# A change to a kernel

A Trainium2 kernel in raw Bass. Each change is traced through the code before it is run; then its result is given, and at the end why.

## The inputs

From the reference program:

~~~python
D_MODEL = 1024
BATCH = 1
SEQ = 512
DEPTH = 2
HEAD_DIM = 64
N_Q_HEADS = 8
N_KV_HEADS = 2
GQA_GROUP = N_Q_HEADS // N_KV_HEADS
WINDOW = 128
ROPE_THETA = 10000.0
RET_HEADS = 4
RET_QK_DIM = 128
RET_V_DIM = 2 * RET_QK_DIM
RET_CHUNK = 128
RET_THETA = 10000.0
D_FF = 4 * D_MODEL
EPS = 1e-6
ATT_Q = N_Q_HEADS * HEAD_DIM
ATT_KV = N_KV_HEADS * HEAD_DIM
RET_QK = RET_HEADS * RET_QK_DIM
RET_V = RET_HEADS * RET_V_DIM
SPLIT_SIZES = (ATT_Q, ATT_KV, ATT_KV, RET_QK, RET_QK, RET_V, RET_V, D_MODEL, D_MODEL)
W_IN = sum(SPLIT_SIZES)
SPLIT_POINTS = tuple(int(v) for v in np.cumsum(SPLIT_SIZES)[:-1])
GRID_W = 64
CTX_LEN = 256
D_MIX = D_MODEL
D_MLSTM = D_MIX // 2
D_NA = D_MIX - D_MLSTM
H_MLSTM = D_MLSTM // HEAD_DIM
H_NA = D_NA // HEAD_DIM
N_GATE = 4 * H_MLSTM
D_IN = 4 * D_MLSTM + 3 * D_NA + N_GATE
MLSTM_CHUNK = 64
NA_ROWS_MAX = 8
NA_COLS = 16
D_FF_2 = 4 * D_MODEL
N_MOD = 6
ROPE_BASE = 10000.0
F_BIAS_LO = 3.0
F_BIAS_HI = 6.0
_drawn_inputs = setup_inputs
def setup_inputs(seed=0):
    out = dict(first_inputs(seed))
    for name, value in second_inputs(seed + 1).items():
        if name != "x":
            out[name + "_2"] = value
    return out
def setup_inputs(seed=0):
    import zlib
    import numpy as np
    out = dict(_drawn_inputs(seed))
    spreads = {}
    factors = {'sinks': 6.938,
     'norm1_g_2': 5.777,
     'mlstm_norm_g_2': 8.0,
     'rpb_2': 8.0,
     'norm2_g_2': 4.381,
     'final_g_2': 2.844}
    for name, (base, spread) in spreads.items():
        noise = np.random.default_rng([zlib.crc32(name.encode()), seed]).standard_normal(out[name].shape)
        drawn = base * np.exp(spread * noise) if base else spread * noise
        out[name] = jnp.asarray(drawn.astype(out[name].dtype))
    for name, factor in factors.items():
        out[name] = (out[name] * factor).astype(out[name].dtype)
    return out
~~~

## The kernel

This version passes the check below. Parts that the changes do not touch are left out, as marked.

~~~python
P = 128
D_MODEL, SEQ, DEPTH = 1024, 512, 2
KT = D_MODEL // P
HALF_KT = KT // 2
TT = SEQ // P
D_FF = 4 * D_MODEL
QUARTERS = D_FF // D_MODEL
EPS = 1e-6
HEAD = 64
WINDOW = 128
ATT_HEADS, ATT_GROUPS = 8, 2
ATT_Q, ATT_KV = 512, 128
RET_HEADS, RET_QK, RET_V = 4, 128, 256
CTX = 256
ALL = CTX + SEQ
# ... lines 16 to 21 stand in the diff
MASKED = -1e30
IN_1 = 48
# ... lines 24 to 50 left out
    at = np.cumsum([0, ATT_Q, ATT_KV, ATT_KV, RET_HEADS * RET_QK, RET_HEADS * RET_QK,
                    RET_HEADS * RET_V, RET_HEADS * RET_V, D_MODEL])
# ... lines 53 to 65 left out
        rows = np.concatenate(pair)
# ... lines 67 to 121 left out
def hybrid_then_dit(nc, dram, out):
# ... lines 123 to 125 left out
    F, R = mybir.dt.float32, mybir.dt.float32r
    ALU, ACT, AX = mybir.AluOpType, mybir.ActivationFunctionType, mybir.AxisListType
    ds = bass.ds
    KB = 1024
    BASE = 16512
    def sb(name, at, shape, dt=F):
        return nc.alloc_sbuf_tensor_at(name, [P, *shape], dt, offset=BASE + int(at))
# ... lines 133 to 138 left out
    CONST = 112 * KB
    c0 = sb("c0", CONST, [3 * P])
    ident, ones, swap_half = c0[:, 0:P], c0[:, P:2 * P], c0[:, 2 * P:3 * P]
# ... lines 142 to 151 left out
    SMALL = VECS + 4 * N_VEC + 24
# ... lines 153 to 158 left out
    tiny = sb("tiny", SMALL + 1088, [2, 16])
    DYN = 135 * KB
# ... lines 161 to 198 left out
    causal = [c2[:, 2 * SEQ:2 * SEQ + P], c2[:, 2 * SEQ + P:2 * SEQ + 2 * P]]
    col_mask = c2[:, 2 * SEQ + 2 * P:C2]
    GATE = CONST + 1536 + 4 * C2
# ... lines 202 to 215 left out
    qn = sb("qn", DYN, [4, ALL])
    kn = sb("kn", DYN + 12 * KB, [4, ALL])
    yn_hi = sb("yn_hi", DYN, [4, ALL], R)
    yn_lo = sb("yn_lo", DYN + 12 * KB, [4, ALL], R)
    vn = sb("vn", DYN + 24 * KB, [ST, H2 * HEAD])
# ... lines 221 to 229 stand in the diff
    qm = sb("qm", 0, [4, ALL])
    km = sb("km", 12 * KB, [4, ALL])
    om = sb("om", OM, [4, ALL])
    hs = sb("hs", DYN + 24 * KB, [ST, H2, HEAD])
# ... lines 234 to 250 left out
    with ctx:
        ps = ctx.enter_context(nc.psum_tensor("ps", [P, 8, SEQ], F))
# ... lines 253 to 260 left out
        bank_read = [sem(f"bank_read{j}") for j in range(RING)]
# ... lines 262 to 283 left out
        units = [(n, g, i) for n in range(TT) for g in range(ATT_GROUPS) for i in range(2)]
        cx_loaded, c2_loaded, xf_done, spilled, reloaded = sem("cx_loaded"), sem("c2_loaded"), sem("xf_done"), sem("spilled"), sem("reloaded")
        mod_ready, gain_ready = sem("mod_ready"), sem("gain_ready")
        z_ready, zrot_ready, ztok_ready, rope_part, rope_2 = sem("z_ready"), sem("zrot_ready"), sem("ztok_ready"), sem("rope_part"), sem("rope_2")
        om_half = sem("om_half")
        bias_loaded = [sem(f"bias_loaded{j}") for j in range(2)]
        bias_ready = sem("bias_ready")
        ns_ready, nsx_done, nsc_done, nmx_done, nneg_ready = sem("ns_ready"), sem("nsx_done"), sem("nsc_done"), sem("nmx_done"), sem("nneg_ready")
        nexp_done, nrec_done, np_ready, npt_ready = sem("nexp_done"), sem("nrec_done"), sem("np_ready"), sem("npt_ready")
        npt_copied, npv_ready, nhi_ready, nlo_ready = sem("npt_copied"), sem("npv_ready"), sem("nhi_ready"), sem("nlo_ready")
# ... lines 294 to 300 left out
        G_VN, G_GATE, G_QM, G_VM, G_OM, G_OUT2, G_UP = 2, 3, 4, 6, 7, 8, 10
        START_2 = DEPTH * G1
# ... lines 303 to 322 stand in the diff
            return list(range(t, CT)) if t < CT else list(range(CT)) + list(range(t, ST))
        def gw_layout(first):
            at, runs, where = 0, [[] for _ in range(ST)], {}
# ... lines 326 to 363 left out
        def _(pe):
# ... lines 365 to 433 left out
                def scores(u):
                    n, g, i = units[u]
                    rows = slice(g * HEAD, (g + 1) * HEAD)
                    keys = slice(max(n - 1, 0) * P, (n + 1) * P)
                    wide = keys.stop - keys.start
                    for e in range(2):
                        last = nc.tensor.matmul(ps[:, 4 + u % 2, e * 2 * P:e * 2 * P + wide], aq[rows, 2 * i + e, n * P:(n + 1) * P],
                                                ak[rows, keys], start=True, stop=True)
                    last.then_inc(sc_ready, 1)
                def weighted(u):
                    n, g, i = units[u]
                    pe.wait_ge(pt_copied, l * N_ATT + (u + 1))
                    if u >= 1:
                        pe.wait_ge(olo_ready, l * N_ATT + u)
                    first = 0 if n else 1
                    for b in range(first, 2):
                        last = nc.tensor.matmul(ps[g * HEAD:(g + 1) * HEAD, 7, 0:2 * P],
                                                av[:, n - 1 + b, g * HEAD:(g + 1) * HEAD], pt_sb[:, u % 2, b, :, :],
                                                start=(b == first), stop=(b == 1))
                    last.then_inc(pv_ready, 1)
# ... lines 454 to 584 left out
            def chunk_2(g, j, hi, lo, need_ctx=True, pads=0, norm=None):
                arrive(g, j, pads)
                for k in range(KT):
                    if norm is not None:
                        pe.wait_ge(hlo_ready, norm * KT + k + 1)
                    last = blocks_2(j, k, hi(k), lo(k), need_ctx)
                last.then_inc(chunk_used, 1 + pads)
            def normed(g, j, need_ctx=True, pads=0, norm=None):
                chunk_2(g, j, lambda k: c_hi[:, k, :], lambda k: c_lo[:, k, :], need_ctx, pads, norm)
            def to_tokens(j, n, x_bank, c_bank):
                pe.wait_ge(z_ready, n + 1)
                for t in range(ST):
                    bank = ps[:, c_bank, t * P:(t + 1) * P] if t < CT else ps[:, x_bank, (t - CT) * P:(t - CT + 1) * P]
# ... lines 598 to 639 stand in the diff
                    if a == 0:
                        pe.wait_ge(lo_ready, g * RING + j + 1)
# ... lines 642 to 655 stand in the diff
                        pe.wait_ge(z_ready, nz + c + 1)
                        nc.tensor.matmul(ps[:, c % 2, :], swap_half, zm[:, c % 2, X], start=True, stop=True).then_inc(zrot_ready, 1)
# ... lines 658 to 684 stand in the diff
                runs, where = gw_layout(first)
                pe.wait_ge(gate_a, L * 3 + 3)
                for t in range(ST):
                    bank = ps[:, 0, t * P:(t + 1) * P] if t < TT else ps[:, 1, (t - TT) * P:(t - TT + 1) * P]
# ... lines 689 to 691 left out
                def scores(h):
                    rows = slice(h % 2 * HEAD, h % 2 * HEAD + HEAD)
                    for s in range(ST):
                        n = h * ST + s
                        b = 2 * (n % 2)
                        t0 = max(first, CT if s >= CT else 0)
                        if s == 0 and h >= 2 and h % 2 == 0:
                            pe.wait_ge(head_done, L * H2 + h - 1)
                        if n >= 2:
                            pe.wait_ge(mg_ready, L * N_UNITS + (n - 1))
                        key = km[rows, h // 2, s * P:(s + 1) * P]
                        nc.tensor.matmul(ps[:, b, t0 * P:SEQ], key, qm[rows, h // 2, t0 * P:SEQ], start=True, stop=True)
                        nc.tensor.matmul(ps[:, b + 1, 0:ALL - SEQ], key, qm[rows, h // 2, SEQ:ALL],
                                         start=True, stop=True).then_inc(ms_ready, 1)
# ... lines 706 to 741 left out
                for f in range(4):
                    for t in range(first, ST):
                        bank = ps[:, 2 * f + 1, t * P:(t + 1) * P] if t < CT else ps[:, 2 * f, (t - CT) * P:(t - CT + 1) * P]
# ... lines 745 to 747 left out
            for L in range(DEPTH):
                need_ctx = L + 1 < DEPTH
                first = 0 if need_ctx else CT
                g0 = START_2 + L * G2
# ... lines 752 to 761 stand in the diff
                        to_tokens(j - 1, nz + j - 1, j - 1, 4 + j - 1)
                to_tokens(3, nz + 3, 3, 7)
                normed(g0 + G_GATE, 0, pads=3)
                for j in range(RING):
# ... lines 766 to 772 stand in the diff
                pe.wait_ge(ylo_ready, L * 4 + 4)
                y_hi = lambda k: ym_hi[:, k, :] if k < 4 else yn_hi[:, k - 4, :]
                y_lo = lambda k: ym_lo[:, k, :] if k < 4 else yn_lo[:, k - 4, :]
                with pe.Fori(0, 2) as i:
# ... lines 777 to 793 left out
        def _(act):
# ... lines 795 to 847 left out
                def take(c):
                    g, j = g0 + (G_RET + c // RING), c % RING
                    act.wait_ge(chunk_used, g * RING + (j + 1))
                    if c >= 2:
                        act.wait_ge(bank_read[(j + 2) % RING], g + (3 if j >= 2 else 2))
                    nc.scalar.activation(stage[:, c % 2, :], ps[:, j, :], ACT.Copy).then_inc(rz_ready, 1)
                    split(g, j)
# ... lines 855 to 946 left out
            def square_2(k, first, read=None):
# ... lines 948 to 951 left out
                nc.scalar.activation(squares_2[k][:, X], x[:, k, :], ACT.Square).then_inc(sq_ready, 1)
            def norm_2(n, first, m, L, col):
                act.wait_ge(sq_used, n + 1)
                nc.scalar.activation(rms[:, 0, first:ST], ps[:, 4, first:ST], ACT.Sqrt, bias=eps[:, 0:1], scale=1.0 / D_MODEL).then_inc(std_ready, 1)
                if m is None:
                    return
                for k in range(KT):
                    act.wait_ge(hf_ready, m * KT + (k + 1))
                    at = L * ADA + col + k
                    if first == 0:
                        nc.scalar.activation(c_hi[:, k, C], hf_2[:, k % 2, C], ACT.Identity, bias=mod[:, 1, at:at + 1])
                    nc.scalar.activation(c_hi[:, k, X], hf_2[:, k % 2, X], ACT.Identity, bias=mod[:, 0, at:at + 1]).then_inc(hhi_ready, 1)
# ... lines 964 to 1032 stand in the diff
                f = slice(64, P)
                act.wait_ge(gate_v, L * 9 + 2)
                nc.scalar.activation(cum_f[f, :], cum_f[f, :], ACT.Exp).then_inc(gate_a, 1)
                act.wait_ge(gate_a, L * 3 + 1)
                nc.scalar.activation(cum_f[f, :], cum_f[f, :], ACT.Ln, bias=ones[f, 0:1]).then_inc(gate_a, 1)
            def gate_rows_end(L):
# ... lines 1039 to 1041 left out
                nc.scalar.activation(key_w[64:P, :], key_w[64:P, :], ACT.Exp, scale=-1.0).then_inc(gate_a, 1)
            def mlstm(L, first):
                runs, where = gw_layout(first)
                last_row = first * P
                def load_maxima(h):
                    act.dma_start(m_row[:, h % 2, :, :], m_spill[:, h, :].rearrange("d (o t) -> o d t", o=1).broadcast_to([P, 2, ALL])).then_inc(m_loaded[h % 2], 16)
# ... lines 1048 to 1096 left out
            act.dma_start(cx[:, :, :], dram["ctx"]).then_inc(cx_loaded, 16)
            act.wait_ge(ada_used, DEPTH * (ADA // 3) + 1)
# ... lines 1099 to 1102 left out
            for L in range(DEPTH):
# ... lines 1104 to 1106 left out
                norm_2(FIRST_MOD + 1 + 2 * L, 0, FIRST_MOD + 2 * L, L, 0)
                act.wait_ge(hlo_ready, (FIRST_MOD + 2 * L + 1) * KT)
                act.dma_start(x_spill, x[:, :, :]).then_inc(spilled, 16)
                act.dma_start(cx_spill, cx[:, :, :]).then_inc(spilled, 16)
# ... lines 1111 to 1123 stand in the diff
                    split(g0 + G_GATE, j)
                neighborhood(L, need_ctx, g0)
                gate_rows(L)
                gate_rows_end(L)
# ... lines 1128 to 1134 stand in the diff
                for k in range(KT):
                    split(g0 + G_OUT2 + k // RING, k % RING)
# ... lines 1137 to 1140 left out
                lo = first * P
# ... lines 1142 to 1166 left out
        def _(dve):
# ... lines 1168 to 1185 left out
                def lower(k):
                    dve.wait_ge(hhi_ready, n * KT + (k + 1))
                    nc.vector.tensor_tensor(h_lo[:, k, :], tmp[:, k % 2, :], h_hi[:, k, :].bitcast(F), ALU.subtract).then_inc(hlo_ready, 1)
# ... lines 1189 to 1226 left out
                def normalised(u):
                    wide = 2 * P if units[u][0] else P
                    c = tiny[:, u % 2, :]
                    dve.wait_ge(exp_done, l * N_ATT + (u + 1))
                    nc.vector.tensor_tensor(c[:, 8:10], c[:, 4:6], c[:, 6:8], ALU.add).then_inc(den_done, 1)
                    dve.wait_ge(den_done, l * (2 * N_ATT) + (2 * u + 1))
                    nc.vector.reciprocal(c[:, 10:12], c[:, 8:10]).then_inc(den_done, 1)
                    dve.wait_ge(den_done, l * (2 * N_ATT) + (2 * u + 2))
                    for e in range(2):
                        last = nc.vector.tensor_scalar(p_sb[:, u % 2, e, 0:wide], p_sb[:, u % 2, e, 0:wide], c[:, 10 + e:11 + e], None, ALU.mult)
                    last.then_inc(p_ready, 1)
# ... lines 1238 to 1413 left out
                def lower(k):
                    dve.wait_ge(hhi_ready, m * KT + (k + 1))
                    at = L * ADA + col + k
                    for part, stream, v, bank in parts:
                        last = nc.vector.scalar_tensor_tensor(c_lo[:, k, part], hf_2[:, k % 2, part], mod[:, v, at:at + 1],
                                                              c_hi[:, k, part].bitcast(F), ALU.add, ALU.subtract)
                    last.then_inc(hlo_ready, 1)
# ... lines 1421 to 1441 left out
            def gate_sums(L):
                fw, bw, both, f = slice(0, 32), slice(32, 64), slice(0, 64), slice(64, P)
                back_c = (bw, slice(CTX - 1, None, -1))
                def scans(dst, first_op, second_op, one, src, step):
                    n = CTX
                    nc.vector.tensor_tensor_scan(dst[fw, :], one(fw, ALL), src[fw, :], 0.0, first_op, second_op)
                    nc.vector.tensor_tensor_scan(dst[bw, C][:, ::-1], one(bw, n), src[bw, C][:, ::-1], 0.0, first_op, second_op).then_inc(gate_v, 1)
                    dve.wait_ge(gate_v, L * 9 + step)
                    nc.vector.tensor_tensor_scan(dst[bw, X][:, ::-1], one(bw, SEQ), src[bw, X][:, ::-1], dst[bw, 0:1], first_op, second_op).then_inc(gate_v, 1)
                    dve.wait_ge(gate_v, L * 9 + step + 1)
                dve.wait_ge(gate_a, L * 3 + 2)
                nc.vector.scalar_tensor_tensor(run_m[both, :], gates[f, :], 0.0, cum_f[f, :], ALU.min, ALU.subtract).then_inc(gate_v, 1)
                dve.wait_ge(gate_v, L * 9 + 3)
                scans(cum_f, ALU.mult, ALU.add, lambda rows, n: ones[rows, 0:1].broadcast_to([32, n]), run_m, 4)
                nc.vector.tensor_tensor(key_w[both, :], gates[both, :], cum_f[both, :], ALU.subtract).then_inc(gate_v, 1)
                dve.wait_ge(gate_v, L * 9 + 6)
                same = {ALL: lambda r: key_w[r, :], CTX: lambda r: key_w[r, C][:, ::-1], SEQ: lambda r: key_w[r, X][:, ::-1]}
# ... lines 1459 to 1477 stand in the diff
                        tokens(j, L * 8 + 4 + j, [vm[:, s, 2 * j:2 * j + 2, 0:HEAD] for s in (slice(0, CT), slice(CT, ST))], c % 2, 2)
                        return
                    dve.wait_ge(z_ready, L * 16 + 5 + c)
                    if n:
                        dve.wait_ge(rope_2, n)
                    nc.vector.tensor_tensor(rope_a[:, :], zm[:, j % 2, X], rope_cos, ALU.mult).then_inc(rope_part, 1)
                    dve.wait_ge(zrot_ready, n + 1)
                    nc.vector.tensor_tensor(rope_b[:, :], ps[:, c % 2, :], rope_sin, ALU.mult).then_inc(bank_read[j], 1)
                    dve.wait_ge(rope_part, n + 1)
# ... lines 1487 to 1521 stand in the diff
                runs, where = gw_layout(first)
# ... lines 1523 to 1532 left out
                def scored(h, a=0, b=ST):
                    for s in range(a, b):
# ... lines 1535 to 1537 left out
                        bank = 2 * (n % 2)
# ... lines 1539 to 1599 left out
                def lower(f):
                    dve.wait_ge(yhi_ready, L * 4 + (f + 1))
                    nc.vector.tensor_tensor(ym_lo[:, f, lo:ALL], yu[:, f, lo:ALL], ym_hi[:, f, lo:ALL].bitcast(F), ALU.subtract).then_inc(ylo_ready, 1)
# ... lines 1603 to 1627 left out
            for L in range(DEPTH):
# ... lines 1629 to 1637 left out
                nc.vector.tensor_scalar(gates[:, X], ps[:, 0, :], b, None, ALU.add).then_inc(bank_read[0], 1)
                dve.wait_ge(bank_read[0], g0 + G_GATE + 3)
                neighborhood(L, need_ctx, g0)
                gate_rows(L)
# ... lines 1642 to 1648 stand in the diff
                    for j in range(RING):
                        add_to_stream(g0 + i + G_OUT2, j, i * 4 + j, L * ADA + 2 * KT, need_ctx)
                modulated(FIRST_MOD + 2 + 2 * L, first, FIRST_MOD + 2 * L + 1, L, V_N2, 3 * KT)
                lo = first * P
                with dve.Fori(0, QUARTERS) as q:
                    with dve.Fori(0, 2) as i:
                        g = g0 + q * 4 + i + G_UP
                        def hidden_lower_2(j):
                            done = q * KT + i * 4 + ((DEPTH + L) * N_MLP + j + 1)
                            dve.wait_ge(uhi_ready, done)
                            one = (slice(None), ds(i * 4 + j, 1), slice(lo, ALL))
                            nc.vector.tensor_tensor(u2_lo[one].rearrange("p o t -> p (o t)"), hf_2[:, j % 2, lo:ALL],
                                                    u2_hi[one].rearrange("p o t -> p (o t)").bitcast(F), ALU.subtract).then_inc(ulo_ready, 1)
# ... lines 1662 to 1669 left out
                        dve.wait_ge(ulo_ready, q * KT + i * 4 + ((DEPTH + L) * N_MLP + RING))
# ... lines 1671 to 1675 left out
def constants_2():
    import numpy as np
    f = np.float32
    p = np.arange(P)
    pos = np.arange(SEQ)
    inv = f(10000.0) ** (-np.arange(16, dtype=f) / f(16))
    d = p % 32
# ... lines 1683 to 1699 stand in the diff
    for g in range(4):
        out[32 * g:32 * g + H2] = b[:, g * H2:(g + 1) * H2].T
# ... lines 1702 to 1727 left out
    dram = {n: nc.dram_tensor(f"in_{n}", list(a.shape), mybir.dt.float32, kind="ExternalInput").ap() for n, a in arrays.items()}
# ... lines 1729 to 1733 left out
~~~

## The check

Each version is built for the chip and then run in the instruction-level simulator with its race detector on. The run must end, and the outputs must be finite and agree with the reference within bounds. A version can fail by a data race, a semaphore race, a deadlock, NaN or inf, wrong values, a read of memory that it has not written, or a refusal by the build. The simulator fills memory that was never written with NaN and refuses most reads of bytes that still belong to an earlier tile.

## Change 1, to the kernel above

~~~diff
--- before.py
+++ after.py
@@ -16,6 +16,7 @@
 ST = ALL // P
 CT = CTX // P
 GRID_W, GRID_ROWS, NA_COLS, NA_ROWS = 64, 8, 16, 8
+NA_KEYS = 2 * P
 H2 = 8
 NMOD = 6
 RING, RAW = 4, 2
@@ -221,9 +222,9 @@
     vm = sb("vm", DYN + 36 * KB, [ST, H2, HEAD + 1])
     OM = DYN + 36 * KB + 4 * ST * H2 * (HEAD + 1)
     AFTER = OM + 12 * KB
-    bias = sb("bias", OM + 10 * KB, [2, (2 * NA_ROWS - 2) * GRID_W])
-    sn = sb("sn", GATE + 3 * KB, [3, ALL])
-    pn = sb("pn", OM + 17 * KB, [2, ALL])
+    bias = sb("bias", OM + 10 * KB, [2, 2, 2 * NA_KEYS])
+    sn = sb("sn", GATE + 3 * KB, [2, 2, NA_KEYS + CTX])
+    pn = sb("pn", OM + 18 * KB, [2, NA_KEYS + CTX])
     zm = sb("zm", OM, [2, ALL])
     rope_a = sb("rope_a", OM + 6 * KB, [SEQ])
     rope_b = sb("rope_b", OM + 8 * KB, [SEQ])
@@ -303,20 +304,26 @@
         X, C = slice(CTX, ALL), slice(0, CTX)
         FIRST_MOD = 2 * DEPTH
         N_UNITS = H2 * ST
+        PAIR_UNITS = H2 // 2 * ST
+        N_X = H2 // 2 * TT
         def natt_units(need_ctx):
-            return [(h, c, t) for c, n in ((0, TT), (1, CT if need_ctx else 0)) for h in range(H2) for t in range(n)]
+            return [(hp, c, t) for c, n in ((0, TT), (1, CT if need_ctx else 0)) for hp in range(H2 // 2) for t in range(n)]
         M_TILES = 12
         def place(u, need_ctx):
-            return u if need_ctx else 3 * (u // 2) + u % 2
+            return (2 if need_ctx else 3) * u + 1
         def tiles_after(u, units, need_ctx, late):
             last = [max(v for v in range(len(units)) if place(v, need_ctx) <= 4 * c + 3 + late) for c in range(M_TILES - 1)]
             return [c for c, v in enumerate(last) if v + 1 == u]
-        N_FILLS = 2 * H2 * TT + H2 * CT
-        def fills_before(u, units):
-            return sum(1 if c else 2 for h, c, t in units[:u])
         def group_end(u, units):
-            h, c, t = units[u]
-            return c * H2 + h if t + 1 == (CT if c else TT) else None
+            hp, c, t = units[u]
+            return c * (H2 // 2) + hp if t + 1 == (CT if c else TT) else None
+        def by_column(ap):
+            return ap.rearrange("p (c r) -> p r c", r=GRID_ROWS)
+        def by_row(ap):
+            return ap.rearrange("p (r c) -> p r c", c=GRID_W)
+        EDGE = NA_COLS // 2
+        def edge_queries(ap):
+            return ap.rearrange("p (a q) -> p a q", q=P // 2)[:, 0:8:7, :]
         def key_tiles(d, t):
             if d == 0:
                 return list(range(t + 1))
@@ -598,42 +605,53 @@
                     last = nc.tensor.transpose(bank, zm[:, j % 2, t * P:(t + 1) * P], ident)
                 last.then_inc(ztok_ready, 1)
             def neighborhood(L, need_ctx, g0):
-                units, base, nz = natt_units(need_ctx), L * N_UNITS, L * 16 + 4
+                units, base, nz = natt_units(need_ctx), L * PAIR_UNITS, L * 16 + 4
                 def scores(u):
-                    h, c, t = units[u]
-                    rows = slice(h % 2 * HEAD, h % 2 * HEAD + HEAD)
-                    if u >= 2:
-                        pe.wait_ge(nneg_ready, base + (u - 1))
+                    hp, c, t = units[u]
                     if u >= 1:
                         pe.wait_ge(nsc_done, base + u)
+                        pe.wait_ge(nsx_done, L * N_X + min(u, N_X))
+                    halves = [slice(0, HEAD), slice(HEAD, P)]
                     at = (0 if c else CTX) + t * P
-                    query = qn[rows, h // 2, at:at + P]
+                    queries = [qn[r, hp, at:at + P] for r in halves]
+                    if t == 0:
+                        keys = [kn[r, hp, X].rearrange("p (s k) -> p s k", k=P)[:, 0:TT:TT - 1, :] for r in halves]
+                    else:
+                        keys = [kn[r, hp, at - P:at + P] for r in halves]
                     if not c:
-                        nc.tensor.matmul(ps[:, 3 + u % 2, :], query, kn[rows, h // 2, X], start=True, stop=True)
-                    nc.tensor.matmul(ps[:, 5, 0:CTX], query, kn[rows, h // 2, C], start=True, stop=True).then_inc(ns_ready, 1)
-                def by_key(u, part):
-                    h, c, t = units[u]
-                    if part == 1 and c:
-                        return
-                    fills = fills_before(u, units) + part
+                        for e in range(2):
+                            nc.tensor.matmul(ps[:, 3 + e, 0:NA_KEYS], queries[e], keys[e], start=True, stop=True)
+                    for e in range(2):
+                        last = nc.tensor.matmul(ps[:, 3 + e, NA_KEYS:NA_KEYS + CTX], queries[e], kn[halves[e], hp, C], start=True, stop=True)
+                    last.then_inc(ns_ready, 1)
+                def by_key(u):
+                    hp, c, t = units[u]
                     pe.wait_ge(np_ready, base + (u + 1))
-                    if fills:
-                        pe.wait_ge(npt_copied, L * N_FILLS + fills)
-                    of_x = part == 0 and not c
-                    for s in range(TT if of_x else CT):
-                        at = s * P + (CTX if of_x else 0)
-                        last = nc.tensor.transpose(ps[:, 6, s * P:(s + 1) * P], sn[:, u % 3, at:at + P], ident)
+                    if u >= 1:
+                        pe.wait_ge(npt_copied, base + u)
+                    at = NA_KEYS if c else 0
+                    for e in range(2):
+                        for s in range(2 if c else 4):
+                            last = nc.tensor.transpose(ps[:, 5 + e, s * P:(s + 1) * P], sn[:, u % 2, e, at + s * P:at + (s + 1) * P], ident)
                     last.then_inc(npt_ready, 1)
                 def weighted(u):
-                    h, c, t = units[u]
-                    rows = slice(h % 2 * HEAD, h % 2 * HEAD + HEAD)
-                    pe.wait_ge(npt_copied, L * N_FILLS + fills_before(u + 1, units))
-                    if c * H2 + h >= 2 and t == 0:
-                        pe.wait_ge(nlo_ready, L * (2 * H2) + c * H2 + h - 1)
-                    keys = CT if c else ST
-                    for s in range(keys):
-                        last = nc.tensor.matmul(ps[rows, 7, t * P:(t + 1) * P], vn[:, s, h * HEAD:(h + 1) * HEAD],
-                                                pn[:, u % 2, s * P:(s + 1) * P], start=(s == 0), stop=(s == keys - 1))
+                    hp, c, t = units[u]
+                    pe.wait_ge(npt_copied, base + (u + 1))
+                    if c * (H2 // 2) + hp >= 1 and t == 0:
+                        pe.wait_ge(nlo_ready, L * H2 + c * (H2 // 2) + hp)
+                    local = [] if c else [CT, CT + TT - 1] if t == 0 else [CT + t - 1, CT + t]
+                    tiles = local + list(range(CT))
+                    for s, tile in enumerate(tiles):
+                        for e in range(2):
+                            rows = slice(e * HEAD, (e + 1) * HEAD)
+                            if c:
+                                bank = ps[rows, 7, t * P:(t + 1) * P]
+                            elif t == 0:
+                                bank = edge_queries(ps[rows, 7, :])
+                            else:
+                                bank = ps[rows, 7, t * P - P // 2:t * P + P // 2]
+                            last = nc.tensor.matmul(bank, vn[:, tile, (2 * hp + e) * HEAD:(2 * hp + e + 1) * HEAD],
+                                                    pn[:, e, s * P:(s + 1) * P], start=(s == 0), stop=(s == len(tiles) - 1))
                     last.then_inc(npv_ready, 1)
                 def parts(c, a, b):
                     g, j = g0 + G_QM + c // RING, c % RING
@@ -642,14 +660,15 @@
                         pe.wait_ge(bank_read[(j + 2) % RING], g + (3 if j >= 2 else 2))
                     if a == KT:
                         pe.wait_ge(bank_read[(j + 3) % RING], g + (3 if j >= 1 else 2))
-                    for i in range(a, b):
+                    end = 2 * KT if need_ctx or c >= RING else KT
+                    for i in range(a, min(b, end)):
                         k = i % KT
                         w = slice(k * P, (k + 1) * P)
                         part, bank = (X, ps[:, c % 2, :]) if i < KT else (C, ps[:, 2, 0:CTX])
                         nc.tensor.matmul(bank, w_hi[:, j, w], c_hi[:, k, part], start=(k == 0), stop=False)
                         nc.tensor.matmul(bank, w_hi[:, j, w], c_lo[:, k, part], start=False, stop=False)
                         last = nc.tensor.matmul(bank, w_lo[:, j, w], c_hi[:, k, part], start=False, stop=(k == KT - 1))
-                    if b == 2 * KT:
+                    if b == end:
                         last.then_inc(chunk_used, 1)
                 def finish(c):
                     if c < 2 * RING:
@@ -658,27 +677,23 @@
                     else:
                         to_tokens(c, nz + c, c % 2, 2)
                 scores(0)
-                scores(1)
                 at = {place(u, need_ctx): u for u in range(len(units))}
                 for c in range(M_TILES):
                     for q in range(4):
                         u = at.get(4 * c + q)
-                        if u is not None and u >= 1:
-                            by_key(u - 1, 1)
-                        parts(c, 4 * q, 4 * q + 2)
                         if u is not None:
-                            if u + 2 < len(units):
-                                scores(u + 2)
-                            by_key(u, 0)
-                        parts(c, 4 * q + 2, 4 * q + 4)
-                        if u is not None and u >= 1:
-                            weighted(u - 1)
+                            if u >= 1:
+                                weighted(u - 1)
+                            if u + 1 < len(units):
+                                scores(u + 1)
+                        parts(c, 4 * q, 4 * q + 4)
+                        if u is not None:
+                            by_key(u)
                         if q == 0 and c:
                             finish(c - 1)
-                by_key(len(units) - 1, 1)
                 weighted(len(units) - 1)
                 finish(M_TILES - 1)
-                pe.wait_ge(nlo_ready, L * (2 * H2) + group_end(len(units) - 1, units) + 1)
+                pe.wait_ge(nlo_ready, L * H2 + group_end(len(units) - 1, units) + 1)
                 for j in range(RING):
                     pe.wait_ge(bank_read[j], g0 + G_VM + 3)
             def mlstm(L, first):
@@ -752,10 +767,9 @@
                 nz = L * 16
                 norm_2(FIRST_MOD + 1 + 2 * L, 0, g0 - 1 if L else None)
                 pe.wait_ge(c2_loaded, 16)
-                with pe.Fori(0, G_VN) as i:
-                    normed(g0 + i, 0, norm=FIRST_MOD + 2 * L)
-                    for j in range(1, RING):
-                        normed(g0 + i, j)
+                for i in range(G_VN):
+                    for j in range(RING):
+                        normed(g0 + i, j, need_ctx or i > 0, norm=None if i or j else FIRST_MOD + 2 * L)
                 for j in range(RING):
                     normed(g0 + G_VN, j)
                     if j > 0:
@@ -766,7 +780,7 @@
                     pe.wait_ge(bank_read[j], g0 + G_GATE + 3)
                 neighborhood(L, need_ctx, g0)
                 for j in range(RING):
-                    normed(g0 + G_OM, j)
+                    normed(g0 + G_OM, j, need_ctx)
                 for j in range(RING):
                     pe.wait_ge(bank_read[j], g0 + G_OM + 3)
                 mlstm(L, first)
@@ -964,69 +978,70 @@
             def z_slot(g, j):
                 act.wait_ge(chunk_used, g * RING + (j + 1))
                 act.wait_ge(bank_read[(j + 2) % RING], g + (3 if j >= 2 else 2))
-            def copy_out(g, j, x_bank, c_bank):
+            def copy_out(g, j, x_bank, c_bank, columns=False):
                 z_slot(g, j)
                 nc.scalar.activation(zm[:, j % 2, C], ps[:, c_bank, 0:CTX], ACT.Copy)
-                nc.scalar.activation(zm[:, j % 2, X], ps[:, x_bank, :], ACT.Copy).then_inc(z_ready, 1)
+                dst, src = zm[:, j % 2, X], ps[:, x_bank, :]
+                if columns:
+                    dst, src = by_column(dst), by_row(src)
+                nc.scalar.activation(dst, src, ACT.Copy).then_inc(z_ready, 1)
                 split(g, j)
-            def load_bias(L, h):
-                act.dma_start(bias[:, h % 2, :], dram["rpb"][L, h, :, :]).then_inc(bias_loaded[h % 2], 16)
+            def load_bias(L, hp):
+                act.dma_start(bias[:, hp % 2, :, :], dram["rpb"][L, hp, :, :, :]).then_inc(bias_loaded[hp % 2], 16)
             def neighborhood(L, need_ctx, g0):
-                units, base = natt_units(need_ctx), L * N_UNITS
+                units, base = natt_units(need_ctx), L * PAIR_UNITS
                 def context_scores(u):
-                    act.wait_ge(ns_ready, base + (u + 1))
-                    if u >= 3:
-                        act.wait_ge(npt_ready, L * N_FILLS + fills_before(u - 2, units))
-                    nc.scalar.activation(sn[:, u % 3, C], ps[:, 5, 0:CTX], ACT.Copy, scale=HEAD ** -0.5).then_inc(nsc_done, 1)
-                def by_key(u, part):
-                    if part == 1 and units[u][1]:
+                    if units[u][1]:
+                        act.wait_ge(ns_ready, base + (u + 1))
+                    else:
+                        act.wait_ge(nsx_done, L * N_X + u + 1)
+                    if u >= 2:
+                        act.wait_ge(npt_ready, base + (u - 1))
+                    nc.scalar.activation(sn[:, u % 2, :, NA_KEYS:NA_KEYS + CTX], ps[:, 3:5, NA_KEYS:NA_KEYS + CTX], ACT.Copy,
+                                         scale=HEAD ** -0.5).then_inc(nsc_done, 1)
+                def by_key(u):
+                    if u >= 1:
+                        act.wait_ge(npv_ready, base + u)
+                    act.wait_ge(npt_ready, base + (u + 1))
+                    wide = CTX if units[u][1] else NA_KEYS + CTX
+                    nc.scalar.activation(pn[:, :, 0:wide], ps[:, 5:7, 0:wide], ACT.Copy).then_inc(npt_copied, 1)
+                def upper(u):
+                    hp, c, t = units[u]
+                    act.wait_ge(npv_ready, base + (u + 1))
+                    if c:
+                        nc.scalar.activation(yn_hi[:, hp, C], ps[:, 7, 0:CTX], ACT.Copy).then_inc(nhi_ready, 1)
                         return
-                    if u >= 2:
-                        act.wait_ge(npv_ready, base + (u - 1))
-                    act.wait_ge(npt_ready, L * N_FILLS + fills_before(u, units) + part + 1)
-                    if part == 0 and not units[u][1]:
-                        nc.scalar.activation(pn[:, u % 2, X], ps[:, 6, :], ACT.Copy).then_inc(npt_copied, 1)
-                        return
-                    nc.scalar.activation(pn[:, u % 2, C], ps[:, 6, 0:CTX], ACT.Copy).then_inc(npt_copied, 1)
-                def upper(u):
-                    h, c, t = units[u]
-                    rows = slice(h % 2 * HEAD, h % 2 * HEAD + HEAD)
-                    act.wait_ge(npv_ready, base + (u + 1))
-                    part = C if c else X
-                    nc.scalar.activation(yn_hi[rows, h // 2, part], ps[rows, 7, 0:part.stop - part.start], ACT.Copy).then_inc(nhi_ready, 1)
-                    if not c and h + 2 < H2:
-                        load_bias(L, h + 2)
+                    nc.scalar.activation(by_row(yn_hi[:, hp, X]), by_column(ps[:, 7, :]), ACT.Copy).then_inc(nhi_ready, 1)
+                    if hp + 2 < H2 // 2:
+                        load_bias(L, hp + 2)
                 def take(c):
                     g, j = g0 + G_QM + c // RING, c % RING
                     if c >= 2 * RING:
                         copy_out(g, j, c % 2, 2)
                         return
                     z_slot(g, j)
-                    nc.scalar.activation((qm, km)[c // RING][:, j, C], ps[:, 2, 0:CTX], ACT.Copy)
+                    if need_ctx or c >= RING:
+                        nc.scalar.activation((qm, km)[c // RING][:, j, C], ps[:, 2, 0:CTX], ACT.Copy)
                     nc.scalar.activation(zm[:, j % 2, X], ps[:, c % 2, :], ACT.Copy).then_inc(z_ready, 1)
                     split(g, j)
                 act.wait_ge(spilled, (L + 1) * 32)
-                context_scores(0)
-                for u in range(len(units)):
-                    wide = CTX if units[u][1] else ALL
-                    if u >= 2:
-                        by_key(u - 2, 1)
-                    if u >= 3 and group_end(u - 3, units) is not None:
-                        upper(u - 3)
+                for u, (hp, c, t) in enumerate(units):
+                    lo = NA_KEYS if c else 0
+                    if u >= 2 and group_end(u - 2, units) is not None:
+                        upper(u - 2)
+                    context_scores(u)
                     act.wait_ge(nneg_ready, base + (u + 1))
-                    nc.scalar.activation(sn[:, u % 3, 0:wide], sn[:, u % 3, 0:wide], ACT.Exp, bias=tiny[:, u % 2, 0:1],
-                                         accum_out=tiny[:, u % 2, 1:2]).then_inc(nexp_done, 1)
-                    if u + 1 < len(units):
-                        context_scores(u + 1)
+                    for e in range(2):
+                        last = nc.scalar.activation(sn[:, u % 2, e, lo:NA_KEYS + CTX], sn[:, u % 2, e, lo:NA_KEYS + CTX], ACT.Exp,
+                                                    bias=tiny[:, u % 2, e:e + 1], accum_out=tiny[:, u % 2, 2 + e:3 + e])
+                    last.then_inc(nexp_done, 1)
                     if u >= 1:
-                        by_key(u - 1, 0)
-                    for c in tiles_after(u, units, need_ctx, 0):
-                        take(c)
-                by_key(len(units) - 2, 1)
-                by_key(len(units) - 1, 0)
+                        by_key(u - 1)
+                    for i in tiles_after(u, units, need_ctx, 0):
+                        take(i)
+                by_key(len(units) - 1)
                 take(M_TILES - 1)
-                by_key(len(units) - 1, 1)
-                for u in range(len(units) - 3, len(units)):
+                for u in range(len(units) - 2, len(units)):
                     if group_end(u, units) is not None:
                         upper(u)
             def gate_rows(L):
@@ -1111,13 +1126,19 @@
                 for t, dst in enumerate((qn, kn)):
                     for j in range(RING):
                         act.wait_ge(chunk_used, (g0 + t) * RING + (j + 1))
-                        nc.scalar.activation(dst[:, j, C], ps[:, 4 + j, 0:CTX], ACT.Copy)
-                        nc.scalar.activation(dst[:, j, X], ps[:, j, :], ACT.Copy).then_inc(bank_read[j], 1)
+                        if need_ctx or t:
+                            nc.scalar.activation(dst[:, j, C], ps[:, 4 + j, 0:CTX], ACT.Copy)
+                        one, bank = by_column(dst[:, j, X]), by_row(ps[:, j, :])
+                        if t == 0:
+                            nc.scalar.activation(one[:, :, 0:2 * EDGE].rearrange("p r (a c) -> p r a c", a=2),
+                                                 bank.rearrange("p r (a c) -> p r a c", c=EDGE)[:, :, 0:GRID_W // EDGE:GRID_W // EDGE - 1, :], ACT.Copy)
+                            one, bank = one[:, :, 2 * EDGE:GRID_W], bank[:, :, EDGE:GRID_W - EDGE]
+                        nc.scalar.activation(one, bank, ACT.Copy).then_inc(bank_read[j], 1)
                         split(g0 + t, j)
                 load_bias(L, 0)
                 load_bias(L, 1)
                 for j in range(RING):
-                    copy_out(g0 + G_VN, j, j, 4 + j)
+                    copy_out(g0 + G_VN, j, j, 4 + j, columns=True)
                 split(g0 + G_GATE, 0)
                 for j in range(1, RING):
                     act.sem_inc(bank_read[j], 1)
@@ -1128,7 +1149,8 @@
                 act.wait_ge(bank_read[3], g0 + G_VM + 3)
                 for j in range(RING):
                     act.wait_ge(chunk_used, (g0 + G_OM) * RING + (j + 1))
-                    nc.scalar.activation(om[:, j, C], ps[:, 4 + j, 0:CTX], ACT.Tanh, scale=0.5)
+                    if need_ctx:
+                        nc.scalar.activation(om[:, j, C], ps[:, 4 + j, 0:CTX], ACT.Tanh, scale=0.5)
                     nc.scalar.activation(om[:, j, X], ps[:, j, :], ACT.Tanh, scale=0.5).then_inc(bank_read[j], 1)
                     split(g0 + G_OM, j)
                 mlstm(L, first)
@@ -1459,19 +1481,24 @@
                 scans(run_m, ALU.max, ALU.max, lambda rows, n: same[n](rows), key_w, 7)
                 nc.vector.tensor_tensor(key_w[f, :], cum_f[both, :], run_m[both, :], ALU.add).then_inc(gate_v, 1)
             def neighborhood(L, need_ctx, g0):
-                units, base = natt_units(need_ctx), L * N_UNITS
+                units, base = natt_units(need_ctx), L * PAIR_UNITS
                 def normalised(u):
-                    wide = CTX if units[u][1] else ALL
+                    lo = NA_KEYS if units[u][1] else 0
                     dve.wait_ge(nexp_done, base + (u + 1))
-                    nc.vector.reciprocal(tiny[:, u % 2, 2:3], tiny[:, u % 2, 1:2]).then_inc(nrec_done, 1)
+                    nc.vector.reciprocal(tiny[:, u % 2, 6:8], tiny[:, u % 2, 2:4]).then_inc(nrec_done, 1)
                     dve.wait_ge(nrec_done, base + (u + 1))
-                    nc.vector.tensor_scalar(sn[:, u % 3, 0:wide], sn[:, u % 3, 0:wide], tiny[:, u % 2, 2:3], None, ALU.mult).then_inc(np_ready, 1)
+                    for e in range(2):
+                        last = nc.vector.tensor_scalar(sn[:, u % 2, e, lo:NA_KEYS + CTX], sn[:, u % 2, e, lo:NA_KEYS + CTX],
+                                                       tiny[:, u % 2, 6 + e:7 + e], None, ALU.mult)
+                    last.then_inc(np_ready, 1)
                 def lower(u):
-                    h, c, t = units[u]
-                    rows, part = slice(h % 2 * HEAD, h % 2 * HEAD + HEAD), C if c else X
-                    dve.wait_ge(nhi_ready, L * (2 * H2) + group_end(u, units) + 1)
-                    nc.vector.tensor_tensor(yn_lo[rows, h // 2, part], ps[rows, 7, 0:part.stop - part.start],
-                                            yn_hi[rows, h // 2, part].bitcast(F), ALU.subtract).then_inc(nlo_ready, 1)
+                    hp, c, t = units[u]
+                    dve.wait_ge(nhi_ready, L * H2 + group_end(u, units) + 1)
+                    if c:
+                        nc.vector.tensor_tensor(yn_lo[:, hp, C], ps[:, 7, 0:CTX], yn_hi[:, hp, C].bitcast(F), ALU.subtract).then_inc(nlo_ready, 1)
+                        return
+                    nc.vector.tensor_tensor(by_row(yn_lo[:, hp, X]), by_column(ps[:, 7, :]), by_row(yn_hi[:, hp, X].bitcast(F)),
+                                            ALU.subtract).then_inc(nlo_ready, 1)
                 def take(c):
                     n, j, g = L * 8 + c, c % RING, g0 + G_QM + c // RING
                     if c >= 2 * RING:
@@ -1487,35 +1514,35 @@
                     dve.wait_ge(bank_read[j], g + 3)
                     nc.vector.tensor_tensor((qm, km)[c // RING][:, j, X], rope_a[:, :], rope_b[:, :], ALU.add).then_inc(rope_2, 1)
                 nc.vector.memset(vm[:, :, :, HEAD:HEAD + 1], 1.0)
-                for u, (h, c, t) in enumerate(units):
-                    wide = CTX if c else ALL
+                for u, (hp, c, t) in enumerate(units):
+                    lo = NA_KEYS if c else 0
                     if c == 0 and t == 0:
-                        table = bias[:, h % 2, :].rearrange("p (e k) -> p e k", k=GRID_W)
-                        dve.wait_ge(bias_loaded[h % 2], (L * 4 + h // 2 + 1) * 16)
-                        nc.vector.tensor_tensor(table, table, col_mask.rearrange("p (o k) -> p o k", o=1).broadcast_to([P, 2 * NA_ROWS - 2, GRID_W]),
-                                                ALU.add).then_inc(bias_ready, 1)
-                        dve.wait_ge(bias_ready, L * H2 + h + 1)
-                    dve.wait_ge(ns_ready, base + (u + 1))
-                    if u >= 3:
-                        dve.wait_ge(npt_ready, L * N_FILLS + fills_before(u - 2, units))
+                        dve.wait_ge(bias_loaded[hp % 2], (L * 2 + hp // 2 + 1) * 16)
+                        for e in range(2):
+                            table = bias[:, hp % 2, e, :].rearrange("p (k r) -> p k r", r=GRID_ROWS)
+                            last = nc.vector.tensor_tensor(table, table, col_mask.rearrange("p (k o) -> p k o", o=1).broadcast_to([P, GRID_W, GRID_ROWS]),
+                                                           ALU.add)
+                        last.then_inc(bias_ready, 1)
+                        dve.wait_ge(bias_ready, L * (H2 // 2) + hp + 1)
                     if not c:
-                        at = (NA_ROWS - 2 - 2 * t) * GRID_W
-                        nc.vector.scalar_tensor_tensor(sn[:, u % 3, X], ps[:, 3 + u % 2, :], HEAD ** -0.5, bias[:, h % 2, at:at + SEQ],
-                                                       ALU.mult, ALU.add).then_inc(nsx_done, 1)
-                        dve.wait_ge(nsx_done, L * (H2 * TT) + h * TT + t + 1)
-                    if u >= 1:
-                        normalised(u - 1)
+                        dve.wait_ge(ns_ready, base + (u + 1))
+                        if u >= 2:
+                            dve.wait_ge(npt_ready, base + (u - 1))
+                        at = NA_KEYS if t else 0
+                        nc.vector.scalar_tensor_tensor(sn[:, u % 2, :, 0:NA_KEYS], ps[:, 3:5, 0:NA_KEYS], HEAD ** -0.5,
+                                                       bias[:, hp % 2, :, at:at + NA_KEYS], ALU.mult, ALU.add).then_inc(nsx_done, 1)
+                        dve.wait_ge(nsx_done, L * N_X + u + 1)
                     dve.wait_ge(nsc_done, base + (u + 1))
-                    nc.vector.tensor_reduce(tiny[:, u % 2, 3:4], sn[:, u % 3, 0:wide], AX.X, ALU.max).then_inc(nmx_done, 1)
+                    nc.vector.tensor_reduce(tiny[:, u % 2, 4:6], sn[:, u % 2, :, lo:NA_KEYS + CTX], AX.X, ALU.max).then_inc(nmx_done, 1)
                     dve.wait_ge(nmx_done, base + (u + 1))
-                    nc.vector.tensor_scalar(tiny[:, u % 2, 0:1], tiny[:, u % 2, 3:4], -1.0, None, ALU.mult).then_inc(nneg_ready, 1)
-                    if u >= 3 and group_end(u - 3, units) is not None:
-                        lower(u - 3)
+                    nc.vector.tensor_scalar(tiny[:, u % 2, 0:2], tiny[:, u % 2, 4:6], -1.0, None, ALU.mult).then_inc(nneg_ready, 1)
+                    if u >= 2 and group_end(u - 2, units) is not None:
+                        lower(u - 2)
+                    normalised(u)
                     for i in tiles_after(u, units, need_ctx, 1):
                         take(i)
-                normalised(len(units) - 1)
                 take(M_TILES - 1)
-                for u in range(len(units) - 3, len(units)):
+                for u in range(len(units) - 2, len(units)):
                     if group_end(u, units) is not None:
                         lower(u)
             def mlstm(L, first):
@@ -1642,7 +1669,7 @@
                 gate_sums(L)
                 for j in range(RING):
                     dve.wait_ge(bank_read[j], g0 + G_OM + 3)
-                    nc.vector.tensor_scalar(om[:, j, :], om[:, j, :], 0.5, 0.5, ALU.mult, ALU.add).then_inc(om_half, 1)
+                    nc.vector.tensor_scalar(om[:, j, first * P:ALL], om[:, j, first * P:ALL], 0.5, 0.5, ALU.mult, ALU.add).then_inc(om_half, 1)
                 mlstm(L, first)
                 dve.wait_ge(reloaded, (L + 1) * 32)
                 with dve.Fori(0, 2) as i:
@@ -1683,17 +1710,28 @@
     ang = np.where((d < 16)[:, None], (pos // GRID_W).astype(f)[None, :], (pos % GRID_W).astype(f)[None, :]) * inv[d % 16][:, None]
     cos, sin = np.cos(ang), np.sin(ang) * np.where(p % HEAD < 32, -1, 1)[:, None]
     key, query = p[:, None], p[None, :]
-    col = p % GRID_W
-    start = np.clip(col - NA_COLS // 2, 0, GRID_W - NA_COLS)[:, None]
-    c = np.arange(GRID_W)[None, :]
-    window = np.where((c >= start) & (c < start + NA_COLS), 0.0, MASKED)
+    window = []
+    for queries, keys in grid_columns():
+        start = np.clip(queries - NA_COLS // 2, 0, GRID_W - NA_COLS)[:, None]
+        window.append(np.where((keys >= start) & (keys < start + NA_COLS), 0.0, MASKED))
     causal = [np.where(seen, 0.0, -MASKED) for seen in (key <= query, key >= query)]
-    return np.concatenate([cos, sin, *causal, window], axis=1).astype(f)
+    return np.concatenate([cos, sin, *causal, *window], axis=1).astype(f)
+def grid_columns():
+    import numpy as np
+    local = np.arange(P) // GRID_ROWS
+    edge = np.where(local < 8, local, local + GRID_W - 16)
+    near = np.concatenate([np.arange(16), np.arange(GRID_W - 16, GRID_W)])[None, :]
+    return (edge, near), (local + 8, np.arange(32)[None, :])
 def bias_tiles(rpb):
     import numpy as np
-    p, e, k = np.arange(P)[:, None, None], np.arange(1, 2 * NA_ROWS - 1)[None, :, None], np.arange(GRID_W)[None, None, :]
-    dc = np.clip(k - p % GRID_W + NA_COLS - 1, 0, 2 * NA_COLS - 2)
-    return np.ascontiguousarray(rpb[:, :, e - p // GRID_W, dc].reshape(*rpb.shape[:2], P, -1))
+    row = np.arange(GRID_ROWS)
+    dr = row[None, None, :] - (np.arange(P) % GRID_ROWS)[:, None, None] + NA_ROWS - 1
+    out = []
+    for queries, keys in grid_columns():
+        dc = np.clip(keys - queries[:, None] + NA_COLS - 1, 0, 2 * NA_COLS - 2)[:, :, None]
+        out.append(rpb[:, :, dr, dc].reshape(*rpb.shape[:2], P, -1))
+    both = np.concatenate(out, axis=3)
+    return np.ascontiguousarray(both.reshape(DEPTH, H2 // 2, 2, P, -1).transpose(0, 1, 3, 2, 4))
 def gate_columns(b):
     import numpy as np
     out = np.zeros((P, b.shape[0]), np.float32)
~~~

### Trace

1. Hunks in order.
 - `NA_KEYS = 256` is new. `bias`, `sn` and `pn` get new shapes, and `pn` a new offset.
 - Helpers: units become head pairs (hp, c, t). `place`, `group_end`, `by_column`, `by_row` and `edge_queries` are new or changed.
 - PE neighborhood: scores go to banks 3 and 4, transposes to 5 and 6, output to 7. `parts` gets `end`, and the slot order changes.
 - PE layer loop: the `Fori` is unrolled. Context blocks are skipped for q and om when `need_ctx` is false.
 - ACT: `copy_out(columns=)`, `load_bias` per pair, `context_scores`/`by_key`/`upper`, permuted `qn`/`kn` copies, `om` context skipped.
 - DVE: paired softmax, `lower`, and `om` limited to `first * P:ALL`.
 - Host: mask and bias tables in column order.

2. Space. `bias` is 2·2·512·4 = 8 KiB, OM+10..18 KiB. `pn` is 2·512·4 = 4 KiB, OM+18..22 KiB, where the old one ended at 23. `sn` is 8 KiB, was 9. Nothing grows outward. Does the bias DMA now hit OM+17..18 too early? Old `pn` had those bytes during the attention, so persistent data such as `c_hi` cannot be there. The norm temporaries are finished, since `load_bias(L, 0)` follows `chunk_used` of both q and k. The buffers near AFTER are left out, so nothing more is claimed.

3. Permutation. `qn` positions are column·8+row, with columns 0..7 and 56..63 first, then 8..55. The destination `one[:, :, 0:16]` as (a=2, c=8) has shape [P,8,2,8]. The source index `0:8:7` picks blocks 0 and 7, the same shape. `kn` and `vn` are in plain column order.
 - t=0 keys are tiles `0:4:3` = 0 and 3, columns 0..15 and 48..63. Edge queries have window start 0 or 48, so they are covered.
 - t=1: queries 8..23, starts 0..15, last key 30; keys `at-P:at+P` are columns 0..31.
 - t=3: queries 40..55, starts 32..47, keys 32..63. Covered.

4. Tables. `grid_columns` gives 32+32 = 64 mask columns, so C2 stays. `dr` is (P,1,8), `dc` (P,32,1); indexing gives (D,H,P,32,8), flattened to 256. Two of them make 512, and the transpose yields [D,4,P,2,512], as the DMA reads. `table` is [P,64,8], matching the mask broadcast. `at = NA_KEYS if t else 0` picks the right half. `dr` spans 0..14.

5. Output placement. t=0 goes to `edge_queries`: columns 0..63 and 448..511. t=1 writes 64..191, t=3 writes 320..447. The union is 512, in column order. `by_column(ps)` to `by_row(yn_hi)` restores row order. For `vn`, tiles [CT, CT+3] or [CT+t-1, CT+t] match the transposed order local then context. For c=1, `pn` columns 0..255 hold the two context tiles.

6. Written bits. The PSUM page says `first_mm` clears a bank per quadrant. In bank 7, e=0 and e=1 hold different quadrants, and each t group ends before the next starts. In banks 3 and 4 the second `start=True` clears bits only; the first product is a finished single matmul. Row tiles: e=0 only bank 3, e=1 only bank 4, so two row tiles never share a bank.

7. Banks 3 and 4 across engines. DVE reads 0:256, then `nsx_done`; ACT waits `nsx_done` L·16+u+1 before reading 256:512. Context units wait `ns_ready`. PE rewrites after both `nsc_done` base+u and `nsx_done` min(u,16). For u=20, L=0, that is 20 and 16, both reachable. Collisions are ordered away.

8. `sn` has two slots. Both writers at u wait `npt_ready` base+u-1, the transposes of u-2. Exp waits `nneg_ready`, which follows the `nsc_done` and `nsx_done` waits. `pn` is single: ACT waits `npv_ready` base+u. Banks 5 and 6: PE waits `npt_copied` base+u. `tiny` fields 0:2, 2:4, 4:6, 6:8 are disjoint. The accumulator at u is written after `nneg_ready(u)`, later on DVE than the reciprocal of u-2, which `nrec_done` closed.

9. Aliases: `yn_hi` lies on `qn`, `yn_lo` on `kn`. Does `upper` destroy live queries or keys? Group (hp, c=0) ends after its four units; it overwrites only X of hp. Context units need only C of `qn` and `kn`. A context group overwrites C of its own hp after its two units. `npv_ready` orders these behind the scores.

10. Counts. Layer 0 has 24 units and 8 groups, so bases L·24 and L·8 hold. Bias loads are two per parity per layer: `(L * 2 + hp // 2 + 1) * 16`. Reload of hp+2 follows the last `npv_ready` of hp, after its bias reads.

11. Deadlock, `need_ctx`: place = 2u+1. First trip, slot 1: scores(1), parts, by_key(0). ACT iteration 1 does exp(1), then by_key(0), so weighted(0) in slot 3 runs. `tiles_after` uses `v + 1 == u`, so `take(c)` is in iteration 2c+2 on ACT and DVE. That needs scores(2c+2), issued at slot 4c+3, and PE asks for `z_ready` at 4c+4. For c=10 that is iteration 22 of 24. Tile 11 comes after the loop, behind ACT's last `by_key`.

12. Deadlock, last layer: place = 3u+1, up to 46. Slot 4 holds unit 1: weighted(0), scores(2), by_key(1), then finish(0). ACT takes tile 0 in iteration 1 after by_key(0); DVE in iteration 2, which needs scores(2) and finish(0), both in slot 4. PE first waits for tile 0's `bank_read` at slot 6. For c=10 both take in iteration 15, whose scores came at slot 43. The group boundary, weighted(4), waits for lower(3), in DVE iteration 5; scores(5) was issued in unit 4's slot.

13. `end`: for c<4 without context, `b == 8` fires `chunk_used` once at q=1; later ranges are empty, with satisfied waits. Skipped `qm`, `qn` context: printed mlstm scores start at t0=2, token 256, and no context units exist. `om` is halved from 256; its later read is left out. The unrolled loop keeps one `norm` wait, enough in PE order.

14. Operands: `tensor_reduce` of [P,2,512] to [P,2] fits. DVE `lower` has one PSUM input. The passing `weighted` already pairs a flat output with a split moving operand. Step slices of 7 and 3 give two elements each.

15. No fault is found in the printed lines. The riskiest new access is single-buffered `pn`, closed by `act.wait_ge(npv_ready, base + u)`. Remaining doubt sits in the unseen `om` consumer and buffers near AFTER. A pass is forecast.

Verdict before the run: it passes the check (chance of passing: 85 in 100).

### Result

The version passed the check. It also gave the right result on a Trainium2 chip.

## Why change 1 passed

A near version failed with a data race:

~~~text
PsumBankConflict: PSUM bank conflict (core 0): Activation READ(ps) and the earlier DVE READ(ps) both use PSUM bank 3, partitions 0-31, and nothing orders them: the earlier instruction is DVE instruction #1149 and engine Activation is only synchronized with DVE instructions through #1145.
[cut]
~~~

From that version to this one:

~~~diff
--- before.py
+++ after.py
@@ -992,5 +992,8 @@
                 units, base = natt_units(need_ctx), L * PAIR_UNITS
                 def context_scores(u):
-                    act.wait_ge(ns_ready, base + (u + 1))
+                    if units[u][1]:
+                        act.wait_ge(ns_ready, base + (u + 1))
+                    else:
+                        act.wait_ge(nsx_done, L * N_X + u + 1)
                     if u >= 2:
                         act.wait_ge(npt_ready, base + (u - 1))
~~~

The most fragile place is score banks 3 and 4. In the old kernel the local scores went to `ps[:, 3 + u % 2, :]` and the context scores to `ps[:, 5, 0:CTX]`, so the DVE and ACT readers used different banks. The change puts both parts of each head into one bank. DVE reads `ps[:, 3:5, 0:NA_KEYS]` and ACT reads `ps[:, 3:5, NA_KEYS:NA_KEYS + CTX]`.

Disjoint columns do not help. The Trainium skill's PSUM page says two engines on one bank and quadrant collide, read against read included.

The passing version makes ACT wait `nsx_done, L * N_X + u + 1` for every local unit, an increment carried by the DVE read itself. Context units have no DVE read of these banks, so `ns_ready` is enough there. PE overwrites only after `nsc_done, base + u` and `nsx_done, L * N_X + min(u, N_X)`.

The near version had only `act.wait_ge(ns_ready, base + (u + 1))`, which PE's scores satisfy for both readers at once. Its message names an Activation READ and DVE READ #1149 in bank 3, partitions 0-31, with ACT synchronized only through #1145. These are likely `context_scores` and the `scalar_tensor_tensor` of a local unit. The page's measured collisions say this could harm a chip run, if the two reads overlap in time; the near version on a chip is not run.

The trace in hindsight. The forecast was right. Step 7 decided it: it quotes ACT's `nsx_done` wait before the read of 256:512 and PE's two waits before rewriting, with 20 and 16 for u=20, both correct. Step 15 ranked `pn` as riskiest, while the near run shows the shared score banks were the place that breaks.

Step 13 is false in "later ranges are empty, with satisfied waits": the ranges are empty, but the `a == KT` wait still stands and can block, as step 12 itself says of slot 6. It can be met, so no deadlock follows.

The slot counts 2c+2, 4c+3, 43 and 46 recount correctly. The result settles, for the run, the doubts about the unseen `om` reader and the buffers near AFTER, which rested on left-out lines.

To carry over. When a change packs results read by DVE and by ACT into one PSUM bank and quadrant, check that one reader waits on the other's completion and not only on the matmul's, even if both only read disjoint columns.
